# A change to a kernel

A Trainium2 kernel in Tile. Each change is traced through the code before it is run; then its result is given, and at the end why.

## The inputs

From the reference program:

~~~python
D_MODEL = 1024
BATCH = 1
SEQ = 512
DEPTH = 2
EPS = 1e-6
D_FF = 2816
CONV_WIDTH = 4
D_RG = D_MODEL // 2
RG_BLOCKS = 8
RG_C = 8.0
ML_HEADS = 4
D_ML = D_MODEL // 2
ML_HEAD_DIM = D_ML // ML_HEADS
ML_CHUNK = 128
D_AB_IN = 2 * D_RG + 4 * D_ML + 2 * ML_HEADS
NSA_HEADS = 16
NSA_GROUPS = 4
NSA_HEAD_DIM = 64
NSA_KV = NSA_GROUPS * NSA_HEAD_DIM
NSA_WIDTH = NSA_HEADS * NSA_HEAD_DIM
CMP_BLOCK = 32
CMP_STRIDE = 16
CMP_HIDDEN = 256
SEL_BLOCK = 64
SEL_TOPN = 8
WINDOW = 256
NSA_QBLOCK = 64
NSA_BRANCHES = 3
D_NSA_IN = NSA_WIDTH + 6 * NSA_KV + NSA_BRANCHES * NSA_HEADS
FORCED_SCORE = 1e6
N_EVEN = (DEPTH + 1) // 2
N_ODD = DEPTH // 2
kernel_name = "hybrid_rglru_mlstm_nsa_macaron"
~~~

The reference program's inputs, by name, type and shape:

~~~text
x: float32 [1, 512, 1024]
ffn1_norm: float32 [2, 1024]
ffn1_w_gu: float32 [2, 1024, 5632]
ffn1_w_down: float32 [2, 2816, 1024]
mix_norm: float32 [2, 1024]
ffn2_norm: float32 [2, 1024]
ffn2_w_gu: float32 [2, 1024, 5632]
ffn2_w_down: float32 [2, 2816, 1024]
ab_w_in: float32 [1, 1024, 3080]
rg_conv_w: float32 [1, 4, 512]
rg_conv_b: float32 [1, 512]
rg_w_r: float32 [1, 8, 64, 64]
rg_b_r: float32 [1, 512]
rg_w_i: float32 [1, 8, 64, 64]
rg_b_i: float32 [1, 512]
rg_lambda: float32 [1, 512]
ml_conv_w: float32 [1, 4, 1024]
ml_conv_b: float32 [1, 1024]
ml_b_i: float32 [1, 4]
ml_b_f: float32 [1, 4]
ml_norm: float32 [1, 512]
ab_w_out: float32 [1, 1024, 1024]
nsa_w_in: float32 [1, 1024, 2608]
nsa_pe_k: float32 [1, 32, 64]
nsa_k_w1: float32 [1, 2048, 256]
nsa_k_b1: float32 [1, 256]
nsa_k_w2: float32 [1, 256, 64]
nsa_pe_v: float32 [1, 32, 64]
nsa_v_w1: float32 [1, 2048, 256]
nsa_v_b1: float32 [1, 256]
nsa_v_w2: float32 [1, 256, 64]
nsa_b_gate: float32 [1, 48]
nsa_w_out: float32 [1, 1024, 1024]
final_norm: float32 [1024]
~~~

## The kernel

This version passes the check below. Parts that the changes do not touch are left out, as marked.

~~~python
import math
from contextlib import ExitStack
import concourse.bass as bass
import concourse.tile as tile
from concourse import mybir
F32 = mybir.dt.float32
F32R = mybir.dt.float32r
AF = mybir.ActivationFunctionType
OP = mybir.AluOpType
P = 128
T = 512
NT = T // P
D = 1024
KT = D // P
DFF = 2816
JT = DFF // P
# ... lines 17 to 24 stand in the diff
PRM = {}
def _prm_columns():
    n = 0
    for name, w in (
        ("ffn1_norm0", 8), ("ffn1_norm1", 8), ("mix_norm0", 8), ("mix_norm1", 8),
        ("ffn2_norm0", 8), ("ffn2_norm1", 8), ("final_norm", 8),
        ("rg_conv_w", 16), ("rg_conv_b", 4), ("rg_b_r", 4), ("rg_b_i", 4),
        ("ml_conv_w", 32), ("ml_conv_b", 8), ("ml_norm", 4), ("ml_b_i", 1), ("ml_b_f", 1),
        ("k_b1", 2), ("v_b1", 2), ("pe_k", 16), ("pe_v", 16), ("b_gate", 1),
    ):
        PRM[name] = n
# ... lines 36 to 42 stand in the diff
        bp = ctx.enter_context(tc.tile_pool(name="bp", bufs=1))
        wp = ctx.enter_context(tc.tile_pool(name="wp", bufs=3))
        tp = ctx.enter_context(tc.tile_pool(name="tp", bufs=2))
        pp = ctx.enter_context(tc.tile_pool(name="pp", bufs=8, space=bass.MemoryType.PSUM))
        X = [cp.tile([P, T], F32, name=f"X{i}", tag=f"X{i}") for i in range(KT)]
        prm = cp.tile([P, NPRM], F32, name="prm")
        ones = cp.tile([P, 2], F32, name="ones")
        ident = cp.tile([P, P], F32, name="ident")
# ... lines 51 to 60 stand in the diff
            c = PRM[name] + i
            return prm[:rows, c:c + 1]
        def psum():
            return pp.tile([P, T], F32, name="ps", bufs=PSB)
# ... lines 65 to 70 stand in the diff
        nc.gpsimd.affine_select(out=ident, in_=ident, compare_op=OP.not_equal, fill=1.0,
                                base=0, pattern=[[-1, P]], channel_multiplier=1)
        def operand(b):
            x = slots((b, b + 1, b + 2, b + 3), F32R, "x")
            return x[:8], x[8:]
        def prep(i, g, x, sq=True):
            gc = col(g, i)
            xh, xl = x[0][i], x[1][i]
            nc.scalar.activation(xh, X[i], AF.Copy, scale=gc)
            nc.vector.scalar_tensor_tensor(xl, X[i], gc, xh.bitcast(F32), op0=OP.mult, op1=OP.subtract)
            if sq:
                square(i)
        def square(i, add=True):
            if i == 0:
                nc.scalar.activation(acc, X[i], AF.Square)
            else:
                sq = tp.tile([P, T], F32, name="t2", bufs=3)
                nc.scalar.activation(sq, X[i], AF.Square)
# ... lines 89 to 94 stand in the diff
        def rsqrt(dst, ms, root):
            t = tp.tile([P, 16], F32, name="rt")[:, :ms.shape[1]]
            nc.vector.reciprocal(dst, root)
            nc.vector.scalar_tensor_tensor(t, dst, -0.5, dst, op0=OP.mult, op1=OP.mult)
            nc.vector.tensor_mul(t, t, ms)
            nc.vector.scalar_tensor_tensor(dst, t, 1.5, dst, op0=OP.add, op1=OP.mult)
        def rms_sum(parts):
            ps = psum()
            for t in range(NT):
                for n, s in enumerate(parts):
                    nc.tensor.matmul(ps[:, 2 * t:2 * t + 2], s[:, t * P:(t + 1) * P], ones,
                                     start=n == 0, stop=n == len(parts) - 1)
            ms = tp.tile([P, NT], F32, name="ms")
            root = tp.tile([P, NT], F32, name="root")
# ... lines 109 to 114 stand in the diff
                nc.tensor.matmul(ps[:, t * P:(t + 1) * P], Rcol[:, t:t + 1].to_broadcast([P, P]), ident,
                                 start=True, stop=True)
            nc.scalar.activation(R, ps, AF.Copy)
            return ps
        def rms():
            rms_sum([acc])
            rms_row()
        def wraw(src, n=CW):
            raw = wp.tile([P, CW], F32, name="raw", bufs=2)
            nc.sync.dma_start(raw[:, :n], src)
            return raw
        def wload(src, n=CW, eng=None):
            with tc.high_priority(offset=AHEAD):
                raw = wraw(src, n)
                hi = wp.tile([P, CW], F32R, name="whi")
                lo = wp.tile([P, CW], F32R, name="wlo")
# ... lines 131 to 140 stand in the diff
            for k in range(KT):
                mm3(ps, hi[:, k * P:(k + 1) * P], lo[:, k * P:(k + 1) * P], x[0][k], x[1][k],
                    k == 0, k == KT - 1)
            return ps
        early = {}
        def ahead(x, name, ids):
            with tc.manual_schedule(engines=PE_ONLY):
                for i in ids:
                    if i == ids[-1]:
                        rms_sum([acc])
                    early[name, i] = proj(a[name][i], x)
                rms_row()
        def proj_steps(src, x, eng, got):
            hi, lo = wload(src, eng=eng)
            ps = psum()
            for k in range(KT):
                mm3(ps, hi[:, k * P:(k + 1) * P], lo[:, k * P:(k + 1) * P], x[0][k], x[1][k],
                    k == 0, k == KT - 1)
# ... lines 159 to 161 left out
            for _ in got[0]:
                pass
            got[0] = got[1](ps)
            yield
        def fm(x, name, i, eng=None, ps=None):
            return early.pop((name, i), None) or proj(a[name][i], x, eng, ps)
        def proj_tok(src, x):
            pss = [psum() for _ in range(NT)]
            for c in range(KT // 2):
                hi, lo = wload(src[c])
                for kk in range(2):
                    k = 2 * c + kk
                    wh, wl = hi[:, kk * T:(kk + 1) * T], lo[:, kk * T:(kk + 1) * T]
                    for t in range(NT):
                        xh = x[0][k][:, t * P:(t + 1) * P]
                        xl = x[1][k][:, t * P:(t + 1) * P]
                        nc.tensor.matmul(pss[t], xh, wh, start=k == 0, stop=False)
# ... lines 179 to 189 stand in the diff
                nc.vector.tensor_mul(t1, pg, R)
# ... lines 191 to 244 stand in the diff
            QT, KTr, SO = (blk(b, F32, n)[:, :4 * T] for b, n in ((8, "qT"), (9, "kT"), (10, "so")))
            V1, NUM = (blk(b, F32, n).rearrange("p (c h e) -> p c h e", c=NT, h=NH)
                       for b, n in ((11, "v1"), (12, "num")))
            hs = slots((13,), F32, "hs")
            misc = blk(14, F32, "misc")
            EP, KQ = slots((15,), F32, "ep"), slots((16,), F32, "kq")
            qT = QT.rearrange("p (h t) -> p h t", h=NH)
            kT = KTr.rearrange("p (h t) -> p h t", h=NH)
            sig_o = SO.rearrange("p (h t) -> p h t", h=NH)
            C = misc[:, :NH * 129].rearrange("p (h e) -> p h e", h=NH)
            h4 = lambda s: s.rearrange("p (h t) -> p h t", h=NH)
            mask = cp.tile([P, P], F32, name="mlmask")
            nc.gpsimd.memset(mask, 0.0)
            nc.gpsimd.affine_select(out=mask, in_=mask, compare_op=OP.is_ge, fill=BIG,
                                    base=0, pattern=[[1, P]], channel_multiplier=-1)
            sel = [ident[0:4, h:h + 1].to_broadcast([4, P]) for h in range(NH)]
            sp = cp.tile([P, 4], F32, name="sp")
            w1 = cp.tile([P, 4], F32, name="spw1")
# ... lines 263 to 290 left out
                y = tp.tile([P, T], F32, name="t2", bufs=3)
                conv(ps, "rg_conv_w", i, 4, "rg_conv_b", rg[i % 2], y)
            def rg_gate(i):
                xc, r, gx = rg[i % 2], rg[2 + i % 2], rg[4 + i]
                for wi, bias, dst in ((0, "rg_b_r", r), (1, "rg_b_i", gx)):
                    pg = psum2()
# ... lines 297 to 343 left out
                y = tp.tile([P, T], F32, name="t2", bufs=3)
                dst = qT[:, i] if i < 4 else kT[:, i - 4]
                conv(ps, "ml_conv_w", i, 8, "ml_conv_b", dst, y)
                z = tp.tile([P, T], F32, name="t1", bufs=3)
# ... lines 348 to 351 left out
                z = tp.tile([P, T], F32, name="t1", bufs=3)
# ... lines 353 to 357 left out
                z = tp.tile([P, T], F32, name="t1", bufs=3)
# ... lines 359 to 392 left out
                    Dt = h4(tp.tile([P, T], F32, name="t2", bufs=3))
# ... lines 394 to 422 left out
            YB = [blk(b, F32R, n)[:, :4 * T].rearrange("p (h t) -> p h t", h=NH) for b, n in ((6, "ybh"), (7, "ybl"))]
# ... lines 424 to 432 left out
            for c in range(NT):
                nc.scalar.activation(sqr[:, c], hn[:, c], AF.Square)
            nc.vector.tensor_reduce(ss, sqr, axis=mybir.AxisListType.X, op=OP.add)
            nc.vector.tensor_scalar(ss, ss, 1.0 / 128, EPS, op0=OP.mult, op1=OP.add)
            root = tp.tile([P, 16], F32, name="root16")
            nc.scalar.activation(root, ss.rearrange("p c h -> p (c h)"), AF.Sqrt)
            rsqrt(fac.rearrange("p c h -> p (c h)"), ss.rearrange("p c h -> p (c h)"), root)
            for i in range(4):
                rg_out(i)
            roots(yah[3].bitcast(F32))
            for c in range(NT):
                cs = slice(c * P, (c + 1) * P)
                nc.vector.tensor_mul(hn[:, c], hn[:, c], fac[:, c].unsqueeze(2).to_broadcast([P, NH, P]))
                py = psum2()
                for h in range(NH):
                    nc.tensor.transpose(h4(py)[:, h], hn[:, c, h], ident)
                z = h4(tp.tile([P, T], F32, name="t2", bufs=3))
                nc.vector.tensor_mul(z, h4(py), sig_o[:, :, cs])
# ... lines 451 to 458 stand in the diff
            KH = slots((4,), F32R, "kh")
            b5, b6, b7 = (blk(b, F32R, f"k{b}") for b in (5, 6, 7))
            KL = [b5[:, m * T:(m + 1) * T] for m in range(2)]
            VC = b5[:, 2 * T:3 * T].rearrange("p (g e) -> p g e", g=NG)
            kw = [t[:, n * 576:(n + 1) * 576] for t in (b6, b7) for n in range(3)]
            KWH, KWL = kw[0:4], kw[4:6]
            V = [t[:, n * 1024:(n + 1) * 1024].rearrange("p (b g e) -> p b g e", b=2, g=NG)
                 for t in (blk(b, F32R, f"v{b}") for b in (8, 9)) for n in range(2)]
            PB = [blk(b, F32, f"pb{b}") for b in (14, 15, 16)]
# ... lines 468 to 471 left out
            gate = PB[0][:, 1792:1984].rearrange("p (t c) -> p t c", t=NT)
            MC = PB[1][:, 1792:1920].rearrange("p (t n) -> p t n", t=NT)
# ... lines 474 to 478 left out
            nc.gpsimd.affine_select(out=masks[:, 4 * P:], in_=masks[:, 4 * P:], compare_op=OP.is_ge, fill=BIG,
                                    base=0, pattern=[[-1, P]], channel_multiplier=1)
            nc.gpsimd.affine_select(out=masks[:, 0:P], in_=masks[:, 0:P], compare_op=OP.is_ge, fill=BIG,
                                    base=-1, pattern=[[1, P]], channel_multiplier=-1)
# ... lines 483 to 485 left out
            nc.gpsimd.affine_select(out=MC, in_=MC, compare_op=OP.is_ge, fill=BIG,
                                    base=-31, pattern=[[P, NT], [-16, 32]], channel_multiplier=1)
            nc.gpsimd.memset(valid0, 1.0)
            nc.gpsimd.affine_select(out=valid0, in_=valid0, compare_op=OP.is_ge, fill=0.0,
                                    base=-31, pattern=[[0, 2]], channel_multiplier=1)
# ... lines 491 to 499 left out
            def cmp_hidden(kv, w1, pe, b1):
# ... lines 501 to 506 left out
                p2 = [psum2(), psum2()]
# ... lines 508 to 557 left out
                y = tp.tile([P, T], F32, name="t1", bufs=3)
# ... lines 559 to 568 left out
            def values():
                pss = proj_tok(a["nsa_v"], x)
                for t in range(NT):
                    pv = pss[t].rearrange("p (b g e) -> p b g e", b=2, g=NG)
                    nc.scalar.activation(V[t][:, :, :, 0:H2], pv, AF.Copy, scale=Rcol[:, t:t + 1])
                    nc.vector.scalar_tensor_tensor(V[t][:, :, :, H2:P], pv, Rcol[:, t:t + 1],
                                                   V[t][:, :, :, 0:H2].bitcast(F32), op0=OP.mult, op1=OP.subtract)
            def gates():
                ps = proj(a["nsa_fm"][8], x)
                gz = tp.tile([P, T], F32, name="t1", bufs=3)
# ... lines 579 to 593 left out
                y = tp.tile([P, T], F32, name="t1", bufs=3)
# ... lines 595 to 621 left out
            def scores(u):
# ... lines 623 to 656 left out
                def last():
# ... lines 658 to 670 left out
            def outputs(u):
                g, qb, par = u
# ... lines 673 to 675 left out
                blocks = [(1, V[k][:, 0, g], k * P) for k in range(qb + 1)]
                blocks += [(2, V[k][:, 1, g], (k - kb0) * P) for k in range(kb0, qb + 1)]
                pairs = [blocks[n:n + 2] for n in range(0, len(blocks), 2)] + [[(0, VC[0:32, g], 0)]]
                parts, po = {}, []
                def turn(n):
                    pair = pairs[n]
                    kk = 32 if pair[0][0] == 0 else P
# ... lines 683 to 688 left out
                    ph = tp.tile([P, T], F32, name="t1", bufs=3).bitcast(F32R)
                    pl = tp.tile([P, T], F32, name="t2", bufs=3).bitcast(F32R)
# ... lines 691 to 695 left out
                def add(n):
                    if n == 0:
                        po.append(psum2())
                    kk, ph, pl = parts.pop(n)
                    for m, (_, v, _) in enumerate(pairs[n]):
                        ms = slice(m * 2 * P, (m + 1) * 2 * P)
                        nc.tensor.matmul(po[0][:, :2 * P], v, ph[:kk, ms], start=n == 0 and m == 0, stop=False)
                        nc.tensor.matmul(po[0][:, :2 * P], v, pl[:kk, ms], start=False,
                                         stop=n == len(pairs) - 1 and m == len(pairs[n]) - 1)
                    if n < len(pairs) - 1:
                        return
                    if g not in OB:
                        OB[g] = blk((12, 13, 0, 1)[g], F32R, f"o{g}")[:, :4 * T].rearrange("p (k t) -> p k t", k=4)
                    if par == 0:
                        sums[0] = tp.tile([P, 2 * P], F32, name="o", bufs=1)
                    o, own, oth = sums[0], half[par], half[1 - par]
                    nc.scalar.activation(o[own], po[0][oth, :2 * P], AF.Copy)
                    nc.vector.tensor_add(o[own], po[0][own, :2 * P], o[own])
                    if par == 1:
                        oh, ol = OB[g][:, 0:2, qs], OB[g][:, 2:4, qs]
                        o = o.rearrange("p (k t) -> p k t", k=2)
                        nc.vector.tensor_copy(oh, o)
# ... lines 718 to 726 stand in the diff
                        mm3(ps, hi[:, k * P:(k + 1) * P], lo[:, k * P:(k + 1) * P], ob[:, k % 2], ob[:, 2 + k % 2],
# ... lines 728 to 735 stand in the diff
                    cmp_in(kv, m)
            hk, hv = cmp_hidden(0, "k_w1", "pe_k", "k_b1"), cmp_hidden(1, "v_w1", "pe_v", "v_b1")
            for f in (lambda: keys(0, 0), lambda: keys(1, 0), values, gates):
                next(hk)
                f()
# ... lines 741 to 747 left out
            def fillers():
                got = [iter(()), None]
                for f, n, m in ((query_parts, 11, (2,)), (query_parts, 12, (3,)), (key_parts, 5, (0, 1)),
                                (key_parts, 7, (1, 1)), (query_parts, 13, (4,)), (query_parts, 14, (5,)),
                                (query_parts, 15, (6,)), (query_parts, 16, (7,))):
                    got[1] = lambda ps, f=f, m=m: f(*m, ps)
                    yield from proj_steps(a["nsa_fm"][n], x, nc.gpsimd, got)
# ... lines 755 to 761 stand in the diff
                    left[0] -= 1
                    next(work, None)
                elif left[1]:
                    left[1] -= 1
                    next(more)
            with tc.manual_schedule(engines=PE_ONLY):
# ... lines 768 to 772 left out
                for n, u in enumerate(units):
                    ou = outputs(u)
                    sc = scores(units[n + 2]) if n + 2 < len(units) else []
                    end, rest = (17, left[0]) if n < 17 else (len(units), left[1])
                    fl = [fill] * -(-rest // (end - n))
# ... lines 778 to 781 left out
                    at = 0
                    for k, (turn, add) in enumerate(ou):
                        turn()
                        to = -(-len(items) * (k + 1) // len(ou))
                        for f in items[at:to]:
                            f()
                        at = to
                        late.append(add)
                        if len(late) > 1:
                            late.pop(0)()
                for f in late:
                    f()
                while left[1]:
                    fill()
# ... lines 796 to 809 stand in the diff
                nc.tensor.matmul(ps[:, :P], ident, ident, start=True, stop=True)
        w0 = [tuple(wp.tile([P, CW], dt, name=nm, bufs=b) for nm, dt, b in
                    (("raw", F32, 2), ("whi", F32R, None), ("wlo", F32R, None))) for _ in range(2)]
        src = a["wgu"][0][0]
        cuts = (0, 1, 4, 8)
        def piece(n):
            cs = slice(cuts[n] * P, cuts[n + 1] * P)
            for w in range(2):
                raw, hi, lo = w0[w]
                nc.sync.dma_start(raw[:, cs], src[w][:, cs])
                nc.scalar.activation(hi[:, cs], raw[:, cs], AF.Copy)
                (nc.gpsimd if n and w else nc.vector).tensor_sub(lo[:, cs], raw[:, cs], hi[:, cs].bitcast(F32))
# ... lines 822 to 865 stand in the diff
    f = np.float32
    r = {}
    r["xT"] = v["x"][0].T.reshape(KT, P, T).transpose(1, 0, 2)
    def mtiles(w):
# ... lines 870 to 876 left out
    for n in range(2):
        for nm in ("ffn1", "ffn2"):
            gus.append(mtiles(v[nm + "_w_gu"][n]).reshape(2, JT, P, D).transpose(1, 0, 2, 3))
            wds.append(mtiles(v[nm + "_w_down"][n]))
    r["wgu"], r["wd"] = np.stack(gus), np.stack(wds)
# ... lines 882 to 889 left out
    r["ab_out"] = mtiles(v["ab_w_out"][0])
    gates = np.zeros((P, 8, P), f)
    for wi, nm in enumerate(("rg_w_r", "rg_w_i")):
        for b in range(8):
            lo = 64 * (b % 2)
# ... lines 895 to 900 left out
    r["nsa_out"] = mtiles(v["nsa_w_out"][0])
# ... lines 902 to 906 left out
    prm = np.zeros((P, NPRM), f)
    def put(name, cols):
        cols = np.asarray(cols)
        prm[:cols.shape[0], PRM[name]:PRM[name] + cols.shape[1]] = cols
# ... lines 911 to 941 left out
~~~

## The check

Each version is built for the chip and then run in the instruction-level simulator with its race detector on. The run must end, and the outputs must be finite and agree with the reference within bounds. A version can fail by a data race, a semaphore race, a deadlock, NaN or inf, wrong values, a read of memory that it has not written, or a refusal by the build. The simulator fills memory that was never written with NaN and refuses most reads of bytes that still belong to an earlier tile. Tile gives a tile its slot at its first write; tiles of one tag take their slots in the order in which the code first writes them, while other ready work may be reordered; a deadlock over slots is found when the kernel is built.

## Change 1, to the kernel above

~~~diff
--- before.py
+++ after.py
@@ -17,8 +17,11 @@
 EPS = 1e-6
 BIG = 1e30
 CW = 1024
-BW = 4 * 516
+BW = {11: 4 * 516, 12: 4 * 516, 14: 4 * 516}
 AHEAD = 90
+SAHEAD = 230
+EV = 320
+H = T // 2
 PSB = 5
 NCMP = 31
 PE_ONLY = {mybir.EngineType.PE}
@@ -36,7 +39,7 @@
         n += w
     return n
 NPRM = _prm_columns()
-def build(tc, a, out, stages=("f0a", "ab", "f0b", "f1a", "nsa", "f1b")):
+def build(tc, a, out):
     nc = tc.nc
     with ExitStack() as ctx:
         cp = ctx.enter_context(tc.tile_pool(name="cp", bufs=1))
@@ -51,10 +54,11 @@
         eps = cp.tile([P, 1], F32, name="eps")
         warm = cp.tile([P, 1], F32, name="warm")
         acc = cp.tile([P, T], F32, name="acc")
+        ng = cp.tile([P, 48], F32, name="ng")
         R = cp.tile([P, T], F32, name="R")
         Rcol = cp.tile([P, NT], F32, name="Rcol")
         def blk(i, dt, name):
-            return bp.tile([P, BW], dt, name=name, tag=f"b{i}")
+            return bp.tile([P, BW.get(i, 4 * T)], dt, name=name, tag=f"b{i}")
         def slots(blocks, dt, name):
             return [t[:, s * T:(s + 1) * T] for t in (blk(b, dt, f"{name}{b}") for b in blocks) for s in range(4)]
         def col(name, i=0, rows=P):
@@ -65,6 +69,7 @@
         def psum2():
             return pp.tile([P, T], F32, name="pt", bufs=8 - PSB)
         nc.scalar.dma_start(prm, a["prm"])
+        nc.scalar.activation(ng, prm[:, 0:48], AF.Copy, scale=-1.0)
         nc.vector.memset(ones, 1.0)
         nc.vector.memset(eps, EPS)
         nc.gpsimd.memset(ident, 0.0)
@@ -89,6 +94,16 @@
                 if add:
                     nc.gpsimd.tensor_add(acc, acc, sq)
                 return sq
+        def square_half(i, t):
+            ts = slice(t * H, (t + 1) * H)
+            if i == 0:
+                nc.scalar.activation(acc[:, ts], X[i][:, ts], AF.Square)
+                return None
+            sq = tp.tile([P, T], F32, name="t2", bufs=3)[:, :H]
+            nc.scalar.activation(sq, X[i][:, ts], AF.Square)
+            if i < KT - 1:
+                nc.gpsimd.tensor_add(acc[:, ts], acc[:, ts], sq)
+            return sq
         def roots(after):
             nc.scalar.activation(warm, after[:, 0:1], AF.Sqrt, scale=0.0, bias=eps)
         roots(eps)
@@ -109,6 +124,25 @@
             nc.scalar.activation(root, ps[:, 0:2 * NT:2], AF.Sqrt, scale=1.0 / D, bias=eps)
             nc.vector.tensor_scalar(ms, ps[:, 0:2 * NT:2], 1.0 / D, EPS, op0=OP.mult, op1=OP.add)
             rsqrt(Rcol, ms, root)
+        def rms_sum_half(t, sq):
+            ps = psum()
+            for c in range(2):
+                n = 2 * t + c
+                nc.tensor.matmul(ps[:, 2 * c:2 * c + 2], acc[:, n * P:(n + 1) * P], ones, start=True, stop=False)
+                nc.tensor.matmul(ps[:, 2 * c:2 * c + 2], sq[:, c * P:(c + 1) * P], ones, start=False, stop=True)
+            ms = tp.tile([P, NT], F32, name="ms")[:, :2]
+            root = tp.tile([P, NT], F32, name="root")[:, :2]
+            nc.scalar.activation(root, ps[:, 0:4:2], AF.Sqrt, scale=1.0 / D, bias=eps)
+            nc.vector.tensor_scalar(ms, ps[:, 0:4:2], 1.0 / D, EPS, op0=OP.mult, op1=OP.add)
+            rsqrt(Rcol[:, 2 * t:2 * t + 2], ms, root)
+        def rms_row_half(t):
+            ps = psum2()
+            for c in range(2):
+                n = 2 * t + c
+                nc.tensor.matmul(ps[:, c * P:(c + 1) * P], Rcol[:, n:n + 1].to_broadcast([P, P]), ident,
+                                 start=True, stop=True)
+            nc.scalar.activation(R[:, t * H:(t + 1) * H], ps[:, :H], AF.Copy)
+            return ps[:, :H]
         def rms_row():
             ps = psum2()
             for t in range(NT):
@@ -131,10 +165,10 @@
                 nc.scalar.activation(hi[:, :n], raw[:, :n], AF.Copy)
                 (eng or nc.vector).tensor_sub(lo[:, :n], raw[:, :n], hi[:, :n].bitcast(F32))
             return hi, lo
-        def mm3(ps, wh, wl, xh, xl, start, stop):
-            nc.tensor.matmul(ps, wh, xh, start=start, stop=False)
-            nc.tensor.matmul(ps, wh, xl, start=False, stop=False)
-            nc.tensor.matmul(ps, wl, xh, start=False, stop=stop)
+        def mm3(ps, wh, wl, xh, xl, start, stop, on=False):
+            nc.tensor.matmul(ps, wh, xh, start=start, stop=False, skip_group_check=on)
+            nc.tensor.matmul(ps, wh, xl, start=False, stop=False, skip_group_check=on)
+            nc.tensor.matmul(ps, wl, xh, start=False, stop=stop, skip_group_check=on)
         def proj(src, x, eng=None, ps=None):
             hi, lo = wload(src, eng=eng)
             ps = ps or psum()
@@ -179,11 +213,175 @@
                         nc.tensor.matmul(pss[t], xl, wh, start=False, stop=False)
                         nc.tensor.matmul(pss[t], xh, wl, start=False, stop=k == KT - 1)
             return pss
-        def ffn(wgu, wd, x, hb, nxt, first=None):
+        QS = ("B11", "Q7", "Q6", "B21", "Q4", "Q5", "B22")
+        class Quarters:
+            halves = True
+            def __init__(self, gname, qb, fb):
+                self.g, self.qb, self.fb = gname, qb, fb
+                self.Q, self.sq = {}, {}
+                f1, f2 = (blk(b, F32, f"qf{b}")[:, :4 * T].rearrange("p (s k t) -> p s k t", s=2, k=4)
+                          for b in fb[:2])
+                self.xg, self.d7, self.b11, self.b21 = f1[:, 0], f1[:, 1], f2[:, 0], f2[:, 1]
+            def tile(self, i, t):
+                self.sq[t] = square_half(i, t)
+                if t:
+                    self.early(i)
+            def early(self, i):
+                g, n = col(self.g, i), ng[:, PRM[self.g] + i:PRM[self.g] + i + 1]
+                if i < 4:
+                    nc.scalar.activation(self.xg[:, i], X[i][:, H:], AF.Copy, scale=g)
+                else:
+                    nc.vector.scalar_tensor_tensor(self.d7[:, i - 4], X[i][:, H:], n, self.xg[:, i - 4],
+                                                   op0=OP.mult, op1=OP.add)
+            def split(self, name, src, parts=1):
+                t = blk(self.qb[QS.index(name)], F32R, f"q{name}")
+                hi, lo = (t[:, n * 4 * H:(n + 1) * 4 * H].rearrange("p (k t) -> p k t", k=4) for n in range(2))
+                for n in range(parts):
+                    ks = slice(n * 4 // parts, (n + 1) * 4 // parts)
+                    nc.scalar.activation(hi[:, ks], src[:, ks], AF.Copy)
+                    nc.vector.tensor_sub(lo[:, ks], src[:, ks], hi[:, ks].bitcast(F32))
+                self.Q[name] = hi, lo
+            def first(self):
+                for i in range(KT):
+                    n = ng[:, PRM[self.g] + i:PRM[self.g] + i + 1]
+                    nc.vector.scalar_tensor_tensor((self.b11, self.b21)[i // 4][:, i % 4], X[i][:, :H], n, R[:, :H],
+                                                   op0=OP.mult, op1=OP.mult)
+                    if i == 3:
+                        self.split("B11", self.b11)
+                self.split("B21", self.b21)
+            def mid(self):
+                with tc.high_priority(offset=60):
+                    rms_sum_half(0, self.sq[0])
+                    rms_row_half(0)
+                    self.first()
+            def second(self, row, parts):
+                f3 = blk(self.fb[2], F32, "qf3")[:, :4 * T].rearrange("p (s k t) -> p s k t", s=2, k=4)
+                q6, q4 = f3[:, 0], f3[:, 1]
+                for n in range(parts):
+                    ks = slice(n * 4 // parts, (n + 1) * 4 // parts)
+                    nc.vector.tensor_mul(self.d7[:, ks], self.d7[:, ks],
+                                         row.unsqueeze(1).to_broadcast([P, 4 // parts, H]))
+                nc.gpsimd.tensor_mul(self.xg, self.xg, R[:, H:].unsqueeze(1).to_broadcast([P, 4, H]))
+                self.split("Q7", self.d7, parts)
+                nc.vector.scalar_tensor_tensor(q6, self.b11, -1.0, self.d7, op0=OP.mult, op1=OP.subtract)
+                self.split("Q6", q6)
+                nc.gpsimd.tensor_add(self.b11, self.xg, self.b11)
+                nc.vector.scalar_tensor_tensor(q4, self.b21, -1.0, q6, op0=OP.mult, op1=OP.subtract)
+                self.split("Q4", q4)
+                nc.gpsimd.tensor_sub(self.xg, self.d7, self.xg)
+                self.split("Q5", self.b11)
+                self.split("B22", self.xg)
+        class Rows:
+            halves = False
+            def __init__(self, gname, base):
+                self.g, self.x = gname, operand(base)
+            def tile(self, i, t):
+                prep(i, self.g, self.x)
+        def closing(prod, upd, fin):
+            for t in range(2 if fin.halves else 1):
+                ts = slice(t * H, (t + 1) * H) if fin.halves else slice(0, T)
+                for i in range(KT):
+                    ps = psum()[:, :ts.stop - ts.start]
+                    prod(i, ps, ts)
+                    upd(i, ps, ts)
+                    fin.tile(i, t)
+                    if t and i == 2:
+                        fin.mid()
+        turns = [0, 0]
+        def parts(m):
+            at = turns[0] % 5
+            turns[0] += 1
+            if at < 3:
+                return wp.tile([P, CW], F32R, name="whi"), wp.tile([P, CW], F32R, name="wlo")
+            t = blk(parts.blocks[at - 3], F32R, f"wx{at}")
+            return t[:, :CW], t[:, CW:2 * CW]
+        def quartered(w, rb):
+            ra, rc = (blk(rb[2 * (turns[1] % 2) + i], F32, f"r{i}")[:, :4 * T].rearrange("p (s c) -> p s c", s=4)
+                      for i in range(2))
+            turns[1] += 1
+            nc.sync.dma_start(ra[:, 0:4:3], w[0].rearrange("p (s c) -> p s c", s=2))
+            nc.sync.dma_start(rc[:, 3], w[1][:, :T])
+            nc.sync.dma_start(rc[:, 0], w[1][:, T:])
+            nc.gpsimd.tensor_add(ra[:, 1], ra[:, 0], rc[:, 3])
+            nc.gpsimd.tensor_add(rc[:, 1], rc[:, 0], rc[:, 3])
+            nc.gpsimd.tensor_add(ra[:, 2], ra[:, 0], rc[:, 1])
+            nc.gpsimd.tensor_add(rc[:, 2], ra[:, 3], ra[:, 2])
+            return {"B11": ra[:, 0:1], "Q7": ra[:, 1:2], "Q6": ra[:, 2:3], "B21": ra[:, 3:4], "Q4": rc[:, 0:1],
+                    "Q5": rc[:, 1:2], "B22": rc[:, 2:3], ("B11", "Q7"): ra[:, 0:2], ("Q6", "B21"): ra[:, 2:4],
+                    ("Q7", "Q6"): ra[:, 1:3], ("Q4", "Q5"): rc[:, 0:2]}
+        def into(jobs):
+            hi, lo = parts(len(jobs))
+            at = 0
+            for W, src, names in jobs:
+                cs = slice(at * T, (at + len(names)) * T)
+                src = src.rearrange("p s c -> p (s c)")
+                nc.scalar.activation(hi[:, cs], src, AF.Copy)
+                nc.vector.tensor_sub(lo[:, cs], src, hi[:, cs].bitcast(F32))
+                for name in names:
+                    W[name] = hi[:, at * T:(at + 1) * T], lo[:, at * T:(at + 1) * T]
+                    at += 1
+        class Pair:
+            def __init__(self, Q, down):
+                self.Q, self.down, self.W = Q, down, {}
+            def load(self, w, rb):
+                with tc.high_priority(offset=SAHEAD):
+                    q = quartered(w, rb)
+                    for names in (("B11", "Q7"), ("Q6", "B21"), ("Q4", "Q5"), ("B22",)):
+                        if names[0] not in self.W and names[-1] not in self.W:
+                            into([(self.W, q[names if len(names) > 1 else names[0]], names)])
+                return self
+            def product(self, ps, name, start):
+                wh, wl = self.W[name]
+                xh, xl = self.Q[name]
+                for k in range(4):
+                    ks = slice(k * P, (k + 1) * P)
+                    mm3(ps[:, :H], wh[:, ks], wl[:, ks], xh[:, k], xl[:, k], start and k == 0, k == 3, not start)
+            def p1(self):
+                self.a, self.t1 = psum(), tp.tile([P, T], F32, name="t1", bufs=3)
+                self.product(self.a, "B11", True)
+                with tc.high_priority(offset=EV):
+                    nc.scalar.activation(self.t1[:, :H], self.a[:, :H], AF.Copy)
+            def p2(self):
+                b = psum()
+                self.product(b, "B21", True)
+                with tc.high_priority(offset=EV):
+                    nc.vector.tensor_add(self.t1[:, :H], b[:, :H], self.t1[:, :H])
+                nc.scalar.activation(self.t1[:, :H], self.t1[:, :H], AF.Silu, scale=-1.0)
+            def p7(self):
+                self.e, self.t2 = psum2(), tp.tile([P, T], F32, name="t2", bufs=3)
+                self.product(self.e, "Q7", True)
+                with tc.high_priority(offset=EV):
+                    nc.scalar.activation(self.t2[:, H:], self.e[:, :H], AF.Copy)
+            def p6(self):
+                self.product(self.a, "Q6", False)
+                with tc.high_priority(offset=EV):
+                    nc.scalar.activation(self.t2[:, :H], self.a[:, :H], AF.Copy)
+            def p4(self):
+                self.product(self.e, "Q4", False)
+                with tc.high_priority(offset=EV):
+                    nc.vector.tensor_add(self.t2[:, :H], self.e[:, :H], self.t2[:, :H])
+            def p5(self):
+                self.product(self.a, "Q5", False)
+                with tc.high_priority(offset=EV):
+                    nc.vector.tensor_add(self.t2[:, H:], self.a[:, :H], self.t2[:, H:])
+            def p3(self):
+                self.product(self.a, "B22", False)
+                with tc.high_priority(offset=EV):
+                    nc.scalar.activation(self.t1[:, H:], self.a[:, :H], AF.Silu, scale=-1.0)
+                with tc.high_priority(offset=EV // 2):
+                    nc.vector.tensor_mul(self.t2, self.t1, self.t2)
+                    self.down(self.t2)
+        def ffn(wgu, wd, x, quarters, lay, fin, first=None):
+            hb, rb, parts.blocks = lay
             hs = slots(hb, F32R, "h")
             HH, HL = hs[0::2], hs[1::2]
-            at = 19 if first else 15
-            wait = []
+            NH = len(HH)
+            def downs(j):
+                def down(t2):
+                    hh, hl = HH[j % NH], HL[j % NH]
+                    nc.scalar.activation(hh, t2, AF.Copy)
+                    nc.vector.tensor_sub(hl, t2, hh.bitcast(F32))
+                return down
             def hidden(j, pg, pu):
                 t1 = tp.tile([P, T], F32, name="t1", bufs=3)
                 t2 = tp.tile([P, T], F32, name="t2", bufs=3)
@@ -191,54 +389,120 @@
                 nc.scalar.activation(t1, t1, AF.Silu)
                 nc.vector.tensor_mul(t2, pu, R)
                 nc.vector.tensor_mul(t2, t1, t2)
-                hh, hl = HH[j], HL[j]
-                nc.scalar.activation(hh, t2, AF.Copy)
-                nc.vector.tensor_sub(hl, t2, hh.bitcast(F32))
-            for j in range(JT):
-                (gh, gl), (uh, ul) = first if first and j == 0 else (wload(wgu[j, 0]), wload(wgu[j, 1]))
-                pg, pu = psum(), psum2()
-                seq = [(k, w) for k in range(KT) for w in range(2)]
-                if j:
-                    seq.sort(key=lambda e: e[1])
-                with tc.manual_schedule(engines=PE_ONLY) if j < 2 else ExitStack():
-                    for n, (k, w) in enumerate(seq):
-                        ks = slice(k * P, (k + 1) * P)
-                        ps, hi, lo = ((pg, gh, gl), (pu, uh, ul))[w]
-                        mm3(ps, hi[:, ks], lo[:, ks], x[0][k], x[1][k], k == 0, k == KT - 1)
-                        if 16 * j + n == at:
-                            rms_sum([acc])
-                        if 16 * j + n == at + 5:
-                            rms_row()
-                wait.append((j, pg, pu))
-                if 16 * j + 15 < at + 5:
-                    continue
-                for args in wait:
-                    hidden(*args)
-                wait.clear()
-            roots(HH[JT - 1].bitcast(F32))
-            for i in range(KT):
-                ps = psum()
-                for c0 in range(0, JT, 8):
-                    n = min(8, JT - c0)
-                    hi, lo = wload(wd[i, :, c0 * P:(c0 + n) * P], n * P)
-                    for k in range(n):
-                        kk = c0 + k
-                        mm3(ps, hi[:, k * P:(k + 1) * P], lo[:, k * P:(k + 1) * P], HH[kk], HL[kk],
-                            kk == 0, kk == JT - 1)
-                nc.vector.scalar_tensor_tensor(X[i], ps, 0.5, X[i], op0=OP.mult, op1=OP.add)
-                nxt(i)
-        def out_proj(w, yh, yl, nxt, lead):
-            for i0, n in ((0, lead), *((i, 1) for i in range(lead, KT))):
-                ts = [(i, *wload(w[i]), psum()) for i in range(i0, i0 + n)]
-                for half in range(2):
-                    for _, hi, lo, ps in ts:
-                        for k in range(4 * half, 4 * half + 4):
-                            mm3(ps, hi[:, k * P:(k + 1) * P], lo[:, k * P:(k + 1) * P], yh[k], yl[k],
-                                k == 0, k == KT - 1)
-                for i, _, _, ps in ts:
-                    nc.vector.tensor_add(X[i], ps, X[i])
-                    nxt(i)
-        def ab(x, nxt):
+                downs(j)(t2)
+            Q = quarters.Q
+            pairs = {}
+            left = []
+            if x:
+                start, at, wait = 3, 19, []
+                for j in range(start):
+                    (gh, gl), (uh, ul) = first if j == 0 else (wload(wgu[j, 0]), wload(wgu[j, 1]))
+                    pg, pu = psum(), psum2()
+                    seq = [(k, w) for k in range(KT) for w in range(2)]
+                    if j:
+                        seq.sort(key=lambda e: e[1])
+                    with tc.manual_schedule(engines=PE_ONLY):
+                        for n, (k, w) in enumerate(seq):
+                            ks = slice(k * P, (k + 1) * P)
+                            ps, hi, lo = ((pg, gh, gl), (pu, uh, ul))[w]
+                            mm3(ps, hi[:, ks], lo[:, ks], x[0][k], x[1][k], k == 0, k == KT - 1)
+                            if 16 * j + n == at:
+                                rms_sum([acc])
+                            if 16 * j + n == at + 5:
+                                rms_row()
+                    wait.append((j, pg, pu))
+                    if j == 1:
+                        for i in range(KT):
+                            quarters.early(i)
+                        quarters.first()
+                        for args in wait:
+                            hidden(*args)
+                        wait.clear()
+                hidden(*wait[0])
+                quarters.second(R[:, H:], 1)
+            else:
+                start = 3
+                pairs = {j: Pair(Q, downs(j)) for j in range(start)}
+                for p, j in ((pairs[j], j) for j in range(start)):
+                    hi, lo = wload(wgu[j, 0])
+                    p.W["B11"], p.W["B21"] = (hi[:, :T], lo[:, :T]), (hi[:, T:], lo[:, T:])
+                p0, p1, p2 = pairs.values()
+                with tc.high_priority(offset=SAHEAD):
+                    q0, q1 = quartered(wgu[0], rb), quartered(wgu[1], rb)
+                    for name in ("Q7", "Q6", "Q4", "Q5", "B22"):
+                        into([(p0.W, q0[name], (name,)), (p1.W, q1[name], (name,))])
+                    q2 = quartered(wgu[2], rb)
+                    for names in (("Q7", "Q6"), ("Q4", "Q5"), ("B22",)):
+                        into([(p2.W, q2[names if len(names) > 1 else names[0]], names)])
+                with tc.manual_schedule(engines=PE_ONLY):
+                    p0.p1()
+                    p0.p2()
+                    with tc.high_priority(offset=EV):
+                        rms_sum_half(1, quarters.sq[1])
+                    p1.p1()
+                    p1.p2()
+                    with tc.high_priority(offset=EV):
+                        row = rms_row_half(1)
+                        quarters.second(row, 2)
+                    p2.p1()
+                    p2.p2()
+                    for f in (p0.p7, p1.p7, p0.p6, p1.p6, p0.p4, p1.p4, p0.p5, p1.p5, p2.p7, p0.p3, p2.p6, p1.p3,
+                              p2.p4, p2.p5):
+                        f()
+                left = [p2.p3]
+            for j0 in range(0, JT, NH):
+                j1 = min(JT, j0 + NH)
+                with tc.manual_schedule(engines=PE_ONLY):
+                    for j in range(max(start, j0), j1):
+                        p = Pair(Q, downs(j)).load(wgu[j], rb)
+                        end = j == j1 - 1
+                        p.p1()
+                        p.p7()
+                        for f in left:
+                            f()
+                        p.p6()
+                        p.p2()
+                        if end:
+                            p.p5()
+                            p.p4()
+                            p.p3()
+                        else:
+                            p.p4()
+                            p.p5()
+                        left = [] if end else [p.p3]
+                if j1 == JT:
+                    roots(HH[(JT - 1) % NH].bitcast(F32))
+                def prod(i, ps, ts):
+                    hi, lo = wload(wd[i, :, j0 * P:j1 * P], (j1 - j0) * P)
+                    for k in range(j1 - j0):
+                        mm3(ps, hi[:, k * P:(k + 1) * P], lo[:, k * P:(k + 1) * P], HH[k][:, ts], HL[k][:, ts],
+                            k == 0, k == j1 - j0 - 1)
+                def upd(i, ps, ts):
+                    nc.vector.scalar_tensor_tensor(X[i][:, ts], ps, 0.5, X[i][:, ts], op0=OP.mult, op1=OP.add)
+                if j1 == JT:
+                    closing(prod, upd, fin)
+                else:
+                    for i in range(KT):
+                        ps = psum()
+                        prod(i, ps, slice(0, T))
+                        upd(i, ps, slice(0, T))
+        def out_proj(w, yh, yl, fin, lead):
+            for t in range(2):
+                ts = slice(t * H, (t + 1) * H)
+                lead = lead if t == 0 else 1
+                for i0, n in ((0, lead), *((i, 1) for i in range(lead, KT))):
+                    tiles = [(i, *wload(w[i]), psum()[:, :H]) for i in range(i0, i0 + n)]
+                    for half in range(2):
+                        for _, hi, lo, ps in tiles:
+                            for k in range(4 * half, 4 * half + 4):
+                                mm3(ps, hi[:, k * P:(k + 1) * P], lo[:, k * P:(k + 1) * P], yh[k][:, ts], yl[k][:, ts],
+                                    k == 0, k == KT - 1)
+                    for i, _, _, ps in tiles:
+                        nc.vector.tensor_add(X[i][:, ts], ps, X[i][:, ts])
+                        fin.tile(i, t)
+                        if t and i == 2:
+                            fin.mid()
+        def ab(x, fin):
             NH = 4
             yah, yal = slots((4,), F32R, "yah"), slots((5,), F32R, "yal")
             rg = slots((6, 7), F32, "rg")
@@ -451,8 +715,8 @@
                 yh, yl = YB[0][:, :, cs], YB[1][:, :, cs]
                 nc.scalar.activation(yh, z, AF.Copy)
                 nc.vector.tensor_sub(yl, z, yh.bitcast(F32))
-            out_proj(a["ab_out"], yah + [YB[0][:, h] for h in range(NH)], yal + [YB[1][:, h] for h in range(NH)], nxt, 3)
-        def nsa(x, nxt):
+            out_proj(a["ab_out"], yah + [YB[0][:, h] for h in range(NH)], yal + [YB[1][:, h] for h in range(NH)], fin, 3)
+        def nsa(x, fin):
             NG, NR, H2 = 4, 4, 64
             top, bot = slice(0, H2), slice(H2, P)
             half = (top, bot)
@@ -718,9 +982,9 @@
                         nc.gpsimd.tensor_sub(ol, o, oh.bitcast(F32))
                 return [(lambda n=n: turn(n), lambda n=n: add(n)) for n in range(len(pairs))]
             probs = {}
-            def out_half(m, nxt):
+            def out_half(m):
                 for i in range(KT):
-                    hi, lo = wload(a["nsa_out"][i][:, m * 4 * P:(m + 1) * 4 * P], 4 * P, None if m else nc.gpsimd)
+                    hi, lo = wload(a["nsa_out"][i][:, m * 4 * P:(m + 1) * 4 * P], 4 * P, nc.gpsimd)
                     ps = psum()
                     for k in range(4):
                         ob = OB[2 * m + k // 2]
@@ -728,8 +992,12 @@
                             k == 0, k == 3)
                         yield
                     nc.vector.tensor_add(X[i], ps, X[i])
-                    if nxt:
-                        nxt(i)
+            def out_prod(i, ps, ts):
+                hi, lo = wload(a["nsa_out"][i][:, 4 * P:], 4 * P)
+                for k in range(4):
+                    ob = OB[2 + k // 2]
+                    mm3(ps, hi[:, k * P:(k + 1) * P], lo[:, k * P:(k + 1) * P], ob[:, k % 2, ts], ob[:, 2 + k % 2, ts],
+                        k == 0, k == 3)
             ahead(x, "nsa_fm", (0, 1, 2, 3))
             for kv in range(2):
                 for m in range(2):
@@ -755,7 +1023,7 @@
                 for _ in got[0]:
                     yield
             units = [(g, qb, par) for g in range(NG) for qb in range(NT) for par in range(2)]
-            work, more = fillers(), out_half(0, None)
+            work, more = fillers(), out_half(0)
             left = [64 + 5, 32]
             def fill():
                 if left[0]:
@@ -796,14 +1064,10 @@
             for _ in more:
                 pass
             roots(OB[3][:, 0].bitcast(F32))
-            for _ in out_half(1, nxt):
-                pass
+            closing(out_prod, lambda i, ps, ts: nc.vector.tensor_add(X[i][:, ts], ps, X[i][:, ts]), fin)
         plan = {"f0a": "ffn1_norm0", "ab": "mix_norm0", "f0b": "ffn2_norm0",
                 "f1a": "ffn1_norm1", "nsa": "mix_norm1", "f1b": "ffn2_norm1"}
-        stages = list(stages)
-        last = []
-        base = 0
-        x = operand(base)
+        x = operand(3)
         ps = psum()
         with tc.manual_schedule(engines=PE_ONLY):
             for _ in range(10):
@@ -822,44 +1086,48 @@
             for i in range(cuts[n], cuts[n + 1]):
                 if i:
                     nc.sync.dma_start(X[i], a["xT"][:, i])
-                prep(i, plan[stages[0]], x, False)
+                prep(i, plan["f0a"], x, False)
         nc.sync.dma_start(X[0], a["xT"][:, 0])
         for n in range(len(cuts) - 1):
             piece(n)
-        first = [w[1:] for w in w0] if stages[0] == "f0a" else None
+        first = [w[1:] for w in w0]
         for i in range(KT):
             square(i)
-        for n, st in enumerate(stages):
-            nbase = 4 if st == "nsa" else base
-            xn = []
-            def nxt(i, n=n, nbase=nbase, xn=xn):
-                if n + 1 == len(stages):
-                    sq = square(i, i < KT - 1)
-                    if i == KT - 1:
-                        last.append(sq)
-                    nc.vector.tensor_scalar(X[i], X[i], col("final_norm", i), None, op0=OP.mult)
-                else:
-                    if not xn:
-                        xn.append(operand(nbase))
-                    prep(i, plan[stages[n + 1]], xn[0])
-            if st == "ab":
-                ab(x, nxt)
-            elif st == "nsa":
-                nsa(x, nxt)
-            else:
-                f = {"f0a": 0, "f0b": 1, "f1a": 2, "f1b": 3}[st]
-                hb = list(range(4, 15)) if base == 0 else list(range(4)) + list(range(8, 15))
-                ffn(a["wgu"][f], a["wd"][f], x, hb, nxt, first if n == 0 else None)
-            base = nbase
-            x = xn[0] if xn else None
-        rms_sum([acc, last[0]])
-        ps = rms_row()
-        for i in range(KT):
-            if i in (2, 4, 6):
-                nc.gpsimd.tensor_mul(X[i], X[i], R)
-            else:
-                nc.vector.tensor_mul(X[i], X[i], ps)
-            nc.sync.dma_start(out[:, i], X[i])
+        class Output:
+            halves = True
+            sq = {}
+            def tile(self, i, t):
+                ts = slice(t * H, (t + 1) * H)
+                self.sq[t] = square_half(i, t)
+                nc.vector.tensor_scalar(X[i][:, ts], X[i][:, ts], col("final_norm", i), None, op0=OP.mult)
+            def put(self, t):
+                ts = slice(t * H, (t + 1) * H)
+                rms_sum_half(t, self.sq[t])
+                ps = rms_row_half(t)
+                for i in range(KT):
+                    if i in (2, 4, 6):
+                        nc.gpsimd.tensor_mul(X[i][:, ts], X[i][:, ts], R[:, ts])
+                    else:
+                        nc.vector.tensor_mul(X[i][:, ts], X[i][:, ts], ps)
+                    nc.sync.dma_start(out[:, i, ts], X[i][:, ts])
+            def mid(self):
+                self.put(0)
+        qb = tuple(range(7))
+        lay = ((7, 8, 9, 10), (13, 14, 15, 16), (11, 12))
+        quarters = Quarters(plan["f0a"], qb, (10, 9, 8))
+        rows = Rows(plan["ab"], 0)
+        ffn(a["wgu"][0], a["wd"][0], x, quarters, lay, rows, first)
+        quarters = Quarters(plan["f0b"], qb, (10, 9, 8))
+        ab(rows.x, quarters)
+        following = Quarters(plan["f1a"], qb, (10, 6, 8))
+        ffn(a["wgu"][1], a["wd"][1], None, quarters, lay, following)
+        rows = Rows(plan["nsa"], 0)
+        ffn(a["wgu"][2], a["wd"][2], None, following, lay, rows)
+        quarters = Quarters(plan["f1b"], (4, 5, 6, 7, 14, 15, 16), (13, 12, 3))
+        nsa(rows.x, quarters)
+        end = Output()
+        ffn(a["wgu"][3], a["wd"][3], None, quarters, ((2, 3, 12, 13), (8, 9, 10, 11), (0, 1)), end)
+        end.put(1)
 def layout(inputs):
     import numpy as np
     v = {k: np.asarray(x) for k, x in inputs.items()}
~~~

### Trace

1. The diff in order.
 - Constants: `BW` becomes per-block (2064 columns for 11, 12, 14, else 2048); `SAHEAD`, `EV`, `H=256` are new; `ng` [128,48] joins pool cp.
 - `square_half`, `rms_sum_half`, `rms_row_half`: half-width norms in `acc`, `Rcol`, `R`, tags t2, ms, root, ps, pt.
 - `mm3` gains `on`.
 - `Quarters`, `Rows`, `closing`: norm finishers on b-tags.
 - `parts`, `quartered`, `into`, `Pair`: seven-product gate/up in psum tags ps and pt.
 - `ffn`: three passes of eight hidden tiles; `out_proj`, `nsa` and the output go by halves.
 - Driver: the stage loop becomes explicit calls with block lists.

2. Space and block widths. Fourteen of the 17 blocks shrink by 64 bytes per partition, and `ng` adds 192, so the total falls. The V1 and NUM rearranges need 4·4·129 = 2064 columns on blocks 11 and 12, which keep them, as does `misc` on 14. The V tiles on 8 and 9 need 2·1024 = 2048. These fit.

3. Is the product algebra right? Let g be gate weights, u up weights, low and high K. `ra[:,0]`=g_lo, `ra[:,3]`=g_hi, `rc[:,3]`=u_lo, `rc[:,0]`=u_hi. Sums: Q7=g_lo+u_lo, Q5=u_lo+u_hi, Q6=g_lo+Q5, B22=g_hi+Q6. For the moving side, with left columns L and right columns r: b11=−L_lo, b21=−L_hi, d7=r_lo−r_hi, q6=L_lo−r_lo+r_hi, Q5=r_lo−L_lo, q4=L_hi−q6, B22=−r_hi. Bank a holds P1, then +P6, +P5, +P3; e holds P7, then +P4. P1+P2 is the negated left gate, undone by `scale=-1.0` in Silu. `t2[:, :H]` = (P1+P6)+(P7+P4) is the left up; `t2[:, H:]` = P7+(P1+P6+P5) is the right up; P1+P6+P5+P3 is the negated right gate. The algebra holds.

4. Does resuming a bank after a read lose the sum? `product(..., False)` passes start=False on the same columns 0..255, whose bits the first `start` matmul set. The Trainium skill's PSUM page says a matmul without `first_mm` adds where the bit is set, and that a synchronised read in mid-group is allowed. The bank is that tile's alone. That suspicion closes.

5. PSUM slots in the else branch. Tag ps takes a0, b, the norm sum, a1, b, a2, b: three stay live plus one or two transients, within five. Tag pt takes the row, e0, e1, e2; e2 needs the row's release, and the row's last reader is the multiply in `second`, which precedes all Q7 products. Tag t1 holds three until `p0.p3`. No cycle there.

6. GpSimd operands. `quartered` adds, `xg` multiplies (by `R`, not by the PSUM row) and `square_half` adds are all in SBUF. `row` from PSUM goes only to VectorE. Legal.

7. Norm halves. For i=7 `square_half` does not add to `acc`; `rms_sum_half` adds that sq by the second matmul. `sq[0]` stays live through t=1, i=1 and 2, so three t2 slots are in use at most, and the adds free two. `Output.put(0)` touches columns 0..255 only, while t=1 updates write 256..511. Those close.

8. Block sharing in the first call, `ffn(a["wgu"][0], ..., x, quarters, lay, rows, first)`. `x = operand(3)` holds tags b3..b6. `quarters` has qb 0..6 and fb (10, 9, 8). `lay` gives hb (7, 8, 9, 10). `first()` after j=1 splits B21 into b3, still read by j=2's matmuls. Can j=2 run without it? Its inputs are weights, x and PSUM banks; pu2 needs pu0 released by `hidden(0)`, which needs R and b7 only. B21 merely waits for j=2, and other ready work may pass it. That does not close a cycle.

9. Hidden slots against the quarter tiles. `hs = slots(hb, F32R, "h")` yields four slots per block: hs[0..3] in b7, hs[4..7] in b8, hs[8..11] in b9, hs[12..15] in b10. With `HH, HL = hs[0::2], hs[1::2]`:
 - HH[0], HH[1] and their lows are in b7;
 - HH[2], HH[3] in b8;
 - HH[4], HH[5] in b9;
 - HH[6], HH[7] in b10.
 The quarter tiles are f1 on b10, f2 on b9, and `f3 = blk(self.fb[2], F32, "qf3")` on b8. For b9 and b10, f1 and f2 are first written by `early` and `first` at j=1 and last read in `second`; h9 and h10 are first written at j=4 and j=6, later. That order is sound.

10. Which of h8 and qf3 is written first in this call? In the `if x:` branch, j=0 and j=1 go through `hidden` after j=1 and land in b7. j=2 stays in `wait`. After the loop the code writes
 `hidden(*wait[0])`
 `quarters.second(R[:, H:], 1)`.
 `hidden(2, ...)` ends in `downs(2)(t2)`, whose `nc.scalar.activation(hh, t2, AF.Copy)` writes HH[2] = hs[4], the first write of h8. Only then does `second` write q6 into qf3. Tag b8 has one slot (`bp` has bufs=1), and tiles of one tag are first written in code order, so h8 takes the slot and qf3 waits for its release.

11. When is h8 released? After all its accessors. The pass j0=0 reads HH[2] in `prod` at k=2, and pass j0=8 writes it again at j=10. So release needs the down matmuls of pass 0 at least. Those read HH[3..7], produced by pairs j=3..7. Pair 3 runs `p1`, `p7`, then `p6`, which reads `self.Q["Q6"]`. Q6 is the split of q6, in qf3. So qf3 waits for h8, h8 waits for the downs, the downs wait for HH[3], and HH[3] waits for Q6 from qf3. The cycle is closed and no engine order can open it, since each edge is a data or slot dependence.

12. Does a middle call have the same cycle? In the else branch j=2's down is in `p2.p3`, put in `left` and run inside pair 3 after `second`; p0 and p1 write b7 only. There qf3 is written first, and its last reader, the Q4 split, precedes h8. `following` with fb (10, 6, 8) finds b10 free in the last pass, which uses HH[0..5]. The last call has fb (13, 12, 3), hb (2, 3, 12, 13): qf3 on b3 is written in `second`, and HH[2] on b3 follows in `p2.p3`. Only the first call breaks the order.

13. Weighing. Algebra, accumulation, PSUM slots and space show no fault. The order on tag b8 in the first feed-forward is certain on every schedule and precedes any run, since a deadlock over slots is found when the kernel is built. The forecast is a deadlock: qf3 waiting on h8 while h8's release depends on qf3.

Verdict before the run: it deadlocks (chance of passing: 4 in 100).

### Result

The version deadlocked.

~~~text
DeadlockException: Deadlock detected!
Tile r1_823 (needed by I-825, InstDMACopy from kernel.py::303) is waiting for a slot of tag 'b16' of pool 'bp' (bufs=1); all of that tag's slots are held by r1_576.
Tile raw_1150 (needed by I-1151, InstDMACopy from kernel.py::158) is waiting for a slot of tag 'raw' (without tag= or offset=, a tile's tag is its name) of pool 'wp' (bufs=2); all of that tag's slots are held by raw_1086, raw_1118.
Tile r0_945 (needed by I-947, InstDMACopy from kernel.py::302) is waiting for a slot of tag 'b13' of pool 'bp' (bufs=1); all of that tag's slots are held by r0_699.
Tile whi_591 (needed by I-593, InstActivation from kernel.py::318) is waiting for a slot of tag 'whi' (without tag= or offset=, a tile's tag is its name) of pool 'wp' (bufs=3); all of that tag's slots are held by whi_480, whi_484, whi_587.
Tile r1_946 (needed by I-948, InstDMACopy from kernel.py::303) is waiting for a slot of tag 'b14' of pool 'bp' (bufs=1); all of that tag's slots are held by r1_700.
Tile wx3_708 (needed by I-709, InstActivation from kernel.py::318) is waiting for a slot of tag 'b11' of pool 'bp' (bufs=1); all of that tag's slots are held by wx3_488.
Tile qf3_443 (needed by I-449, InstTensorScalarPtr from kernel.py::266) is waiting for a slot of tag 'b8' of pool 'bp' (bufs=1); all of that tag's slots are held by h8_191.
Tile r0_1343 (needed by I-1345, InstDMACopy from kernel.py::302) is waiting for a slot of tag 'b15' of pool 'bp' (bufs=1); all of that tag's slots are held by r0_822.
Tile wx4_711 (needed by I-712, InstActivation from kernel.py::318) is waiting for a slot of tag 'b12' of pool 'bp' (bufs=1); all of that tag's slots are held by wx4_584.
If the tiles on a line above must be live at the same time, raise bufs= for their tag or give some of them another tag.
  line 1206, in kernel: with tile.TileContext(nc) as tc:
~~~

## Trying a fix

Step 11 already found this cycle: the message's `qf3_443`, needed by I-449, waits for tag `b8`, bufs=1, held by `h8_191`. The other lines queue behind pair 3. One repair is to let `qf3` take `b8` before `h8`, as in the middle calls.

~~~diff
--- before.py
+++ after.py
@@ -419,6 +419,6 @@
                             hidden(*args)
                         wait.clear()
+                quarters.second(R[:, H:], 1)
                 hidden(*wait[0])
-                quarters.second(R[:, H:], 1)
             else:
                 start = 3
~~~

`qf3` now takes `b8` first. Its last reader, the Q4 split, waits on `b4` only for the matmuls of j=2 on `x`, which need neither `h8` nor pair 3. Then `h8` follows. `hidden(2)` holds two PSUM banks and one slot each of t1 and t2 meanwhile, none of which `second` needs. Space is unchanged. The remaining risk is a fault in later calls or in values that this early deadlock hid. Chance of passing: 82 in 100.

The patched version passed the check.

The run confirms the write order on `b8` as the fault, and no second fault showed in the simulator; the patched version was not run on a chip. The patch cures it and keeps the whole change, giving up only an `h8` write before `qf3` is read out. The forecast's "holds two PSUM banks and one slot each of t1 and t2 meanwhile" is false: the multiplies of `hidden(2)` can run first and free the two banks and t1, so while the `hh` write waits only t2 need be held.

## Why change 1 failed

The rule, stated with the check, is that tiles of one tag are first written in the order in which the code writes them. With one slot, the tile written first must be able to finish without the later one. The `hh` write also stood in the passing kernel, where no quarter tile shared its block.

On a chip. The build stops while the instructions are being ordered, so no program exists and nothing reaches a chip.

The trace in hindsight. The forecast was right. Steps 10 and 11 decided it, and the pass after a swap of the two calls bears them out.

Step 8 has one false claim: "pu2 needs pu0 released by `hidden(0)`". Tag pt has 8 − 5 = 3 slots, and pu0, pu1 and the row tile fill them. The row tile is freed by its single copy to R, since `rms_row()`'s return is unused there, so pu2 need not wait for pu0. The verdict did not rest on it. The step's finding that B21 on block 3 closes no cycle is borne out: the patched version leaves that split where it was and passes.

Two smaller claims are also off. Step 5 says that e2 needs the row's release, but `p0.p4` and `p1.p4` precede `p2.p7`, so the slot of e0 or e1 would serve as well. Step 1's three passes of eight hidden tiles are 8, 8 and 6, since JT is 22. Neither bears on the verdict.

Step 12's finding that only the first call breaks the order agrees with the pass, since the patch touches that call's branch alone.

To carry over. When a change puts two tiles on one single-buffered tag, list their first writes in code order, and check that no use of the earlier tile, read or write, depends on the later tile. Do it for each call separately, since a first call with its own branch can order them differently.
